# Loading the input activations in two column halves, with the start signal for the first normalisation split between two engines

A Trainium2 kernel in raw Bass, reviewed for correctness before it was run.

## The reference

~~~python
import jax
import jax.numpy as jnp
from jax import lax
import numpy as np
D_MODEL = 1024
BATCH = 1
SEQ = 256
DEPTH = 2
HEAD_DIM = 64
ROPE_THETA = 10000.0
NORM_EPS = 1e-6
Q_BLOCK = 128
D_FF = 2816
A_HEADS = 4
IDX_HEADS = 4
IDX_DIM = 64
DSA_TOPK_MAX = 256
B_HEADS = 4
MOBA_BLOCK = 256
MOBA_TOPK = 3
C_HEADS = 8
C_GROUPS = 2
C_REP = C_HEADS // C_GROUPS
CMP_BLOCK = 32
CMP_STRIDE = 16
CMP_HIDDEN = 128
SLC_BLOCK = 64
SLC_TOPN = 16
WINDOW = 512
FORCE_SCORE = 1e30
N_BRANCH = 3
A_WIDTH = A_HEADS * HEAD_DIM
B_WIDTH = B_HEADS * HEAD_DIM
C_WIDTH = C_HEADS * HEAD_DIM
IN_SIZES = (A_WIDTH, 2 * HEAD_DIM, IDX_HEADS * IDX_DIM, IDX_DIM, IDX_HEADS, 3 * B_WIDTH, C_WIDTH, 6 * C_GROUPS * HEAD_DIM, 3 * C_HEADS, N_BRANCH * D_MODEL)
IN_COLS = sum(IN_SIZES)
kernel_name = 'hybrid_dsa_moba_nsa_macaron'
def _rmsnorm(x, g):
    xf = x.astype(jnp.float32)
    y = xf * lax.rsqrt(jnp.mean(xf * xf, axis=-1, keepdims=True) + NORM_EPS)
    return (y * g.astype(jnp.float32)).astype(x.dtype)
def _swiglu(x, w_gate, w_up, w_down):
    return (jax.nn.silu(x @ w_gate) * (x @ w_up)) @ w_down
def _rope(x, pos):
    half = x.shape[-1] // 2
    inv = ROPE_THETA ** (-jnp.arange(half, dtype=jnp.float32) / half)
    ang = pos.astype(jnp.float32)[:, None] * inv[None, :]
    cos = jnp.cos(ang)[:, None, :]
    sin = jnp.sin(ang)[:, None, :]
    xf = x.astype(jnp.float32)
    x1, x2 = xf[..., :half], xf[..., half:]
    return jnp.concatenate([x1 * cos - x2 * sin, x1 * sin + x2 * cos], axis=-1).astype(x.dtype)
def _masked_softmax(s, mask):
    s = jnp.where(mask, s.astype(jnp.float32), -jnp.inf)
    m = jnp.max(s, axis=-1, keepdims=True)
    m = jnp.where(jnp.isfinite(m), m, 0.0)
    p = jnp.exp(s - m)
    den = jnp.sum(p, axis=-1, keepdims=True)
    return p / jnp.where(den > 0, den, 1.0)
def _qslice(a, q0):
    return lax.dynamic_slice_in_dim(a, q0, Q_BLOCK, axis=1)
def _sweep(fn, T):
    out = lax.map(fn, jnp.arange(T // Q_BLOCK))
    nC, B, Qb, H, dh = out.shape
    return jnp.transpose(out, (1, 0, 2, 3, 4)).reshape(B, nC * Qb, H * dh)
def _dsa_attention(q, k, v, iq, ik, iw):
    T = q.shape[1]
    topk = min(DSA_TOPK_MAX, T // 4)
    kpos = jnp.arange(T)
    idx_scale = (IDX_HEADS * IDX_DIM) ** -0.5
    scale = HEAD_DIM ** -0.5
    gather = jax.vmap(lambda a, i: a[i])
    def block(c):
        q0 = c * Q_BLOCK
        tq = q0 + jnp.arange(Q_BLOCK)
        logits = jnp.einsum('bqhe,bse->bqhs', _qslice(iq, q0), ik)
        score = jnp.einsum('bqh,bqhs->bqs', _qslice(iw, q0).astype(jnp.float32), jax.nn.relu(logits).astype(jnp.float32)) * idx_scale
        score = jnp.where(kpos[None, None, :] <= tq[None, :, None], score, -jnp.inf)
        _, sel = lax.top_k(score, topk)
        k_sel = gather(k, sel)
        v_sel = gather(v, sel)
        s = jnp.einsum('bqhd,bqkd->bqhk', _qslice(q, q0), k_sel) * scale
        p = _masked_softmax(s, (sel <= tq[None, :, None])[:, :, None, :])
        return jnp.einsum('bqhk,bqkd->bqhd', p.astype(v.dtype), v_sel)
    return _sweep(block, T)
def _moba_attention(q, k, v):
    B, T, H, dh = q.shape
    scale = dh ** -0.5
    nb = max(-(-T // MOBA_BLOCK), MOBA_TOPK + 1)
    pad = ((0, 0), (0, nb * MOBA_BLOCK - T), (0, 0), (0, 0))
    kp = jnp.pad(k, pad)
    vp = jnp.pad(v, pad)
    kb = kp.reshape(B, nb, MOBA_BLOCK, H, dh)
    kmean = jnp.mean(kb.astype(jnp.float32), axis=2)
    kbh = jnp.transpose(kb, (0, 3, 1, 2, 4))
    vbh = jnp.transpose(vp.reshape(B, nb, MOBA_BLOCK, H, dh), (0, 3, 1, 2, 4))
    bi = jnp.arange(B)[:, None, None, None]
    hi = jnp.arange(H)[None, None, :, None]
    blk = jnp.arange(nb)
    def block(c):
        q0 = c * Q_BLOCK
        tq = q0 + jnp.arange(Q_BLOCK)
        own = q0 // MOBA_BLOCK
        qc = _qslice(q, q0)
        gate = jnp.einsum('bqhd,bnhd->bqhn', qc.astype(jnp.float32), kmean)
        gate = jnp.where(blk < own, gate, -jnp.inf)
        _, sel = lax.top_k(gate, MOBA_TOPK)
        k_sel = kbh[bi, hi, sel]
        v_sel = vbh[bi, hi, sel].reshape(B, Q_BLOCK, H, MOBA_TOPK * MOBA_BLOCK, dh)
        s_sel = jnp.einsum('bqhd,bqhjsd->bqhjs', qc, k_sel).reshape(B, Q_BLOCK, H, MOBA_TOPK * MOBA_BLOCK)
        m_sel = jnp.repeat(sel < own, MOBA_BLOCK, axis=-1)
        k_own = lax.dynamic_slice_in_dim(kp, own * MOBA_BLOCK, MOBA_BLOCK, axis=1)
        v_own = lax.dynamic_slice_in_dim(vp, own * MOBA_BLOCK, MOBA_BLOCK, axis=1)
        s_own = jnp.einsum('bqhd,bshd->bqhs', qc, k_own)
        m_own = (own * MOBA_BLOCK + jnp.arange(MOBA_BLOCK))[None, :] <= tq[:, None]
        s = jnp.concatenate([s_sel, s_own], axis=-1) * scale
        mask = jnp.concatenate([m_sel, jnp.broadcast_to(m_own[None, :, None, :], (B, Q_BLOCK, H, MOBA_BLOCK))], axis=-1)
        p = _masked_softmax(s, mask).astype(v.dtype)
        n_sel_keys = MOBA_TOPK * MOBA_BLOCK
        return (jnp.einsum('bqhm,bqhmd->bqhd', p[..., :n_sel_keys], v_sel)
                + jnp.einsum('bqhs,bshd->bqhd', p[..., n_sel_keys:], v_own))
    return _sweep(block, T)
def _compress(kv, pos_emb, w1, w2):
    B, T, G, dh = kv.shape
    nc = (T - CMP_BLOCK) // CMP_STRIDE + 1
    idx = jnp.arange(nc)[:, None] * CMP_STRIDE + jnp.arange(CMP_BLOCK)[None, :]
    blk = kv[:, idx] + pos_emb[:, None, :]
    flat = jnp.transpose(blk, (0, 1, 3, 2, 4)).reshape(B, nc, G, CMP_BLOCK * dh)
    return jax.nn.gelu(flat @ w1) @ w2
def _nsa_attention(q_raw, q_rot, k_cmp, v_cmp, k_slc, v_slc, k_win, v_win, gates):
    B, T = q_raw.shape[0], q_raw.shape[1]
    G, R, dh = C_GROUPS, C_REP, HEAD_DIM
    scale = dh ** -0.5
    nc = k_cmp.shape[1]
    ns = T // SLC_BLOCK
    n_sel = min(SLC_TOPN, ns)
    cmp_start = jnp.arange(nc) * CMP_STRIDE
    cmp_last = cmp_start + CMP_BLOCK - 1
    slc_start = jnp.arange(ns) * SLC_BLOCK
    overlap = ((cmp_start[:, None] < slc_start[None, :] + SLC_BLOCK) & (slc_start[None, :] <= cmp_last[:, None])).astype(jnp.float32)
    blk = jnp.arange(ns)
    k_sb = jnp.transpose(k_slc.reshape(B, ns, SLC_BLOCK, G, dh), (0, 3, 1, 2, 4))
    v_sb = jnp.transpose(v_slc.reshape(B, ns, SLC_BLOCK, G, dh), (0, 3, 1, 2, 4))
    wpad = ((0, 0), (WINDOW, 0), (0, 0), (0, 0))
    k_wp = jnp.pad(k_win, wpad)
    v_wp = jnp.pad(v_win, wpad)
    win_off = jnp.arange(WINDOW + Q_BLOCK) - WINDOW
    bi = jnp.arange(B)[:, None, None, None]
    gi = jnp.arange(G)[None, None, :, None]
    def block(c):
        q0 = c * Q_BLOCK
        tq = q0 + jnp.arange(Q_BLOCK)
        qn = _qslice(q_raw, q0).reshape(B, Q_BLOCK, G, R, dh)
        qr = _qslice(q_rot, q0).reshape(B, Q_BLOCK, G, R, dh)
        s_c = jnp.einsum('bqgrd,bngd->bqgrn', qn, k_cmp) * scale
        p_c = _masked_softmax(s_c, (cmp_last[None, :] <= tq[:, None])[None, :, None, None, :])
        o_c = jnp.einsum('bqgrn,bngd->bqgrd', p_c.astype(v_cmp.dtype), v_cmp)
        imp = jnp.einsum('bqgrn,nj->bqgj', p_c, overlap)
        jq = tq // SLC_BLOCK
        adm = blk[None, :] <= jq[:, None]
        forced = (blk[None, :] == 0) | (blk[None, :] == jq[:, None]) | (blk[None, :] == jq[:, None] - 1)
        score = jnp.where(adm[None, :, None, :], imp, -jnp.inf)
        score = jnp.where((adm & forced)[None, :, None, :], FORCE_SCORE, score)
        _, sel = lax.top_k(score, n_sel)
        k_sel = k_sb[bi, gi, sel]
        v_sel = v_sb[bi, gi, sel].reshape(B, Q_BLOCK, G, n_sel * SLC_BLOCK, dh)
        s_s = jnp.einsum('bqgrd,bqgjsd->bqgrjs', qr, k_sel).reshape(B, Q_BLOCK, G, R, n_sel * SLC_BLOCK) * scale
        kpos = (sel[..., None] * SLC_BLOCK + jnp.arange(SLC_BLOCK)).reshape(B, Q_BLOCK, G, n_sel * SLC_BLOCK)
        p_s = _masked_softmax(s_s, (kpos <= tq[None, :, None, None])[:, :, :, None, :])
        o_s = jnp.einsum('bqgrm,bqgmd->bqgrd', p_s.astype(v_slc.dtype), v_sel)
        k_wc = lax.dynamic_slice_in_dim(k_wp, q0, WINDOW + Q_BLOCK, axis=1)
        v_wc = lax.dynamic_slice_in_dim(v_wp, q0, WINDOW + Q_BLOCK, axis=1)
        kpos_w = q0 + win_off
        diff = tq[:, None] - kpos_w[None, :]
        mask_w = (diff >= 0) & (diff < WINDOW) & (kpos_w[None, :] >= 0)
        s_w = jnp.einsum('bqgrd,bkgd->bqgrk', qr, k_wc) * scale
        p_w = _masked_softmax(s_w, mask_w[None, :, None, None, :])
        o_w = jnp.einsum('bqgrk,bkgd->bqgrd', p_w.astype(v_win.dtype), v_wc)
        g = _qslice(gates, q0).reshape(B, Q_BLOCK, G, R, 3)
        o = g[..., 0:1] * o_c + g[..., 1:2] * o_s + g[..., 2:3] * o_w
        return o.reshape(B, Q_BLOCK, C_HEADS, dh)
    return _sweep(block, T)
def setup_inputs(seed: int = 0) -> dict:
    key = jax.random.key(seed)
    k = jax.random.split(key, 22)
    L, D = DEPTH, D_MODEL
    def nrm(kk, shape, fan_in):
        return jax.random.normal(kk, shape, jnp.float32) * (fan_in ** -0.5)
    def gain(kk, shape):
        return 1.0 + 0.05 * jax.random.normal(kk, shape, jnp.float32)
    cmp_in = CMP_BLOCK * HEAD_DIM
    return {
        'x': jax.random.normal(k[0], (BATCH, SEQ, D), jnp.float32),
        'ffn1_norm': gain(k[1], (L, D)),
        'ffn1_w_gate': nrm(k[2], (L, D, D_FF), D),
        'ffn1_w_up': nrm(k[3], (L, D, D_FF), D),
        'ffn1_w_down': nrm(k[4], (L, D_FF, D), D_FF),
        'mix_norm': gain(k[5], (L, D)),
        'w_in': nrm(k[6], (L, D, IN_COLS), D),
        'cmp_pos_k': 0.1 * jax.random.normal(k[7], (L, CMP_BLOCK, HEAD_DIM), jnp.float32),
        'cmp_w1_k': nrm(k[8], (L, cmp_in, CMP_HIDDEN), cmp_in),
        'cmp_w2_k': nrm(k[9], (L, CMP_HIDDEN, HEAD_DIM), CMP_HIDDEN),
        'cmp_pos_v': 0.1 * jax.random.normal(k[10], (L, CMP_BLOCK, HEAD_DIM), jnp.float32),
        'cmp_w1_v': nrm(k[11], (L, cmp_in, CMP_HIDDEN), cmp_in),
        'cmp_w2_v': nrm(k[12], (L, CMP_HIDDEN, HEAD_DIM), CMP_HIDDEN),
        'w_branch_a': nrm(k[13], (L, A_WIDTH, D), A_WIDTH),
        'w_branch_b': nrm(k[14], (L, B_WIDTH, D), B_WIDTH),
        'w_branch_c': nrm(k[15], (L, C_WIDTH, D), C_WIDTH),
        'w_out': nrm(k[16], (L, D, D), D),
        'ffn2_norm': gain(k[17], (L, D)),
        'ffn2_w_gate': nrm(k[18], (L, D, D_FF), D),
        'ffn2_w_up': nrm(k[19], (L, D, D_FF), D),
        'ffn2_w_down': nrm(k[20], (L, D_FF, D), D_FF),
        'final_norm': gain(k[21], (D,)),
    }
def reference(x, ffn1_norm, ffn1_w_gate, ffn1_w_up, ffn1_w_down, mix_norm, w_in,
              cmp_pos_k, cmp_w1_k, cmp_w2_k, cmp_pos_v, cmp_w1_v, cmp_w2_v,
              w_branch_a, w_branch_b, w_branch_c, w_out,
              ffn2_norm, ffn2_w_gate, ffn2_w_up, ffn2_w_down, final_norm):
    B, T, D = x.shape
    pos = jnp.arange(T)
    cuts = np.cumsum(IN_SIZES)[:-1].tolist()
    for l in range(DEPTH):
        x = x + 0.5 * _swiglu(_rmsnorm(x, ffn1_norm[l]), ffn1_w_gate[l], ffn1_w_up[l], ffn1_w_down[l])
        h = _rmsnorm(x, mix_norm[l])
        a_q, a_kv, i_q, i_k, i_w, b_qkv, c_q, c_kv, c_g, m_g = jnp.split(h @ w_in[l], cuts, axis=-1)
        a_q = _rope(a_q.reshape(B, T, A_HEADS, HEAD_DIM), pos)
        a_k = _rope(a_kv[..., None, :HEAD_DIM], pos)[:, :, 0]
        a_v = a_kv[..., HEAD_DIM:]
        i_q = _rope(i_q.reshape(B, T, IDX_HEADS, IDX_DIM), pos)
        i_k = _rope(i_k[:, :, None, :], pos)[:, :, 0]
        y_a = _dsa_attention(a_q, a_k, a_v, i_q, i_k, i_w) @ w_branch_a[l]
        b_qkv = b_qkv.reshape(B, T, 3, B_HEADS, HEAD_DIM)
        y_b = _moba_attention(_rope(b_qkv[:, :, 0], pos), _rope(b_qkv[:, :, 1], pos), b_qkv[:, :, 2]) @ w_branch_b[l]
        c_q = c_q.reshape(B, T, C_HEADS, HEAD_DIM)
        c_kv = c_kv.reshape(B, T, 6, C_GROUPS, HEAD_DIM)
        k_cmp = _compress(c_kv[:, :, 0], cmp_pos_k[l], cmp_w1_k[l], cmp_w2_k[l])
        v_cmp = _compress(c_kv[:, :, 1], cmp_pos_v[l], cmp_w1_v[l], cmp_w2_v[l])
        c_gates = jax.nn.sigmoid(c_g.reshape(B, T, C_HEADS, 3))
        y_c = _nsa_attention(c_q, _rope(c_q, pos), k_cmp, v_cmp,
                             _rope(c_kv[:, :, 2], pos), c_kv[:, :, 3],
                             _rope(c_kv[:, :, 4], pos), c_kv[:, :, 5], c_gates) @ w_branch_c[l]
        g = jax.nn.sigmoid(m_g.reshape(B, T, N_BRANCH, D))
        x = x + (g[:, :, 0] * y_a + g[:, :, 1] * y_b + g[:, :, 2] * y_c) @ w_out[l]
        x = x + 0.5 * _swiglu(_rmsnorm(x, ffn2_norm[l]), ffn2_w_gate[l], ffn2_w_up[l], ffn2_w_down[l])
    return _rmsnorm(x, final_norm)
_drawn_inputs = setup_inputs
def setup_inputs(seed=0):
    import zlib
    import numpy as np
    out = dict(_drawn_inputs(seed))
    spreads = {}
    factors = {'cmp_pos_k': 8.0}
    for name, (base, spread) in spreads.items():
        noise = np.random.default_rng([zlib.crc32(name.encode()), seed]).standard_normal(out[name].shape)
        drawn = base * np.exp(spread * noise) if base else spread * noise
        out[name] = jnp.asarray(drawn.astype(out[name].dtype))
    for name, factor in factors.items():
        out[name] = (out[name] * factor).astype(out[name].dtype)
    return out
~~~

## The kernel before

This version passed the check below.

Parts that the change does not touch are left out, as marked.

~~~python
from contextlib import ExitStack
import numpy as np
import concourse.bass as bass
from concourse import mybir
F32 = mybir.dt.float32
F32R = mybir.dt.float32r
BF16 = mybir.dt.bfloat16
ALU = mybir.AluOpType
ACT = mybir.ActivationFunctionType
AX_X = mybir.AxisListType.X
ds = bass.ds
P = 128
SEQ, D, DFF, DEPTH = 256, 1024, 2816, 2
NT = SEQ // P
KD = D // P
HD = 64
EPS = 1e-6
ATT_SCALE = HD ** -0.5
IDX_SCALE = (4 * HD) ** -0.5
TOPK = SEQ // 4
NCMP, CMP_STRIDE, CMP_BLOCK = 15, 16, 32
CPAD = 16
BIG = 1e30
FILL = -3.0e38
TAKEN = -3.4e38
A_Q, A_K, A_V, I_Q, I_K, I_W = 0, 256, 320, 384, 640, 704
B_Q, B_K, B_V, C_Q = 708, 964, 1220, 1476
C_KC, C_VC, C_KS, C_VS, C_KW, C_VW, C_G, M_G = 1988, 2116, 2244, 2372, 2500, 2628, 2756, 2780
NPROJ = M_G
LASTU = NPROJ - 5 * 512
SLAB = 2048
FSTEP = 256
NSTEP = DFF // FSTEP
FFN_SLABS = 3 * NSTEP
MIX_SLABS = 33
LAYER_SLABS = 2 * FFN_SLABS + MIX_SLABS
M_CK, M_CV = 13, 14
S_CK, S_CV = FFN_SLABS + M_CK, FFN_SLABS + M_CV
LAYER_SPLITS = LAYER_SLABS - 2
M_BR, M_WO = 25, 29
QBLK = {"A": 0, "I": 2, "B": 4, "R": 6}
KBLK = {"A": 0, "I": 1, "B": 2, "S": 4, "W": 6}
NQB, NKB, NRB = 10, 8, 18
ROPE = {
# ... lines 45 to 48 left out
    4: [(C_KS, 2, 14, True)],
    5: [(C_KW, 2, 16, True)],
}
FILLS = [((0, 1), ("qs", 0), ("qs", 1)), ((2, 3), ("k", 0), ("q", 2)), ((4, 5), ("q", 3), ("k", 1)),
         ((6, 7), ("qs", 4), ("qs", 5)), ((8, 9), ("k", 2), ("k", 3)), ((10, 11), ("qs", 6), ("qs", 7)),
         ((12, 13), ("qs", 8), ("qs", 9)), ((14, 15), ("k", 4), ("k", 5)), ((16, 17), ("k", 6), ("k", 7)),
         ((18, 19), ("n", 0), ("n", 1)), ((20, 21), ("n", 2), ("n", 3))]
NFILL = len(FILLS) + 2
T1 = 5
PAIRS = ["I", "C", "B", "S0", "S1", "W0", "W1", "A"]
NPOS = len(PAIRS) + 2
V_STEPS = 185
SETUP_WARM, SETUP_G = 1, 17
def build(nc, x_in, ffn1_w_gate, ffn1_w_up, ffn1_w_down, w_in, cmp_w1_k, cmp_w2_k, cmp_w1_v, cmp_w2_v,
          w_branch_a, w_branch_b, w_branch_c, w_out, ffn2_w_gate, ffn2_w_up, ffn2_w_down, final_norm,
          rows_dram, cos_t, sin_t, out):
    ctx = ExitStack()
    with ctx:
        def sb(name, shape, dt=F32):
            return ctx.enter_context(nc.sbuf_tensor(name, shape, dt))
        def sem(name):
            return ctx.enter_context(nc.semaphore(name))
        raw = sb("raw", [P, 3, SLAB])
        whi = sb("whi", [P, 3, SLAB], F32R)
        wlo = sb("wlo", [P, 3, SLAB], F32R)
        x = sb("x", [P, NT, D])
        ht_hi = sb("ht_hi", [P, KD, SEQ], F32R)
        ht_lo = sb("ht_lo", [P, KD, SEQ], F32R)
        at_hi = sb("at_hi", [P, 2, SEQ], F32R)
        at_lo = sb("at_lo", [P, 2, SEQ], F32R)
        scr = sb("scr", [P, 4 * SEQ])
        sg = scr[:, 0:512].rearrange("p (t c) -> p t c", t=NT)
        act = scr[:, 512:1024].rearrange("p (t c) -> p t c", t=NT)
        kvs = scr[:, :].rearrange("p (v g c) -> p v g c", v=2, g=2)
        pr = sb("proj", [P, NT, NPROJ])
        gr = sb("gates", [P, NT * 3 * D])
        gate = gr[:, :].rearrange("p (t b c) -> p t b c", t=NT, b=3)
        rs = gr[:, 0:NT * NRB * P].rearrange("p (t b c) -> p t b c", t=NT, b=NRB)
        cmpm = gr[:, NT * NRB * P:NT * NRB * P + 1024].rearrange("p (v j c) -> p v j c", v=2, j=16)
        q_t = sb("q_t", [P, NQB, SEQ])
        k_t = sb("k_t", [P, NKB, 2, SEQ])
        prob = sb("prob", [P, 2, 1536])
        qn_t = prob[:, 1, 512:1536].rearrange("p (b c) -> p b c", b=4)
        p_t = sb("p_t", [P, 3, 512])
        hid_rows = p_t[0:2 * CPAD, 0, 0:2 * P]
        cos_s = sb("cos_s", [P, NT, HD])
        sin_s = sb("sin_s", [P, NT, HD])
        rtmp = prob[:, 0, 0:NT * 8 * HD].rearrange("p (t h c) -> p t h c", t=NT, h=8)
        last_ms = sb("last_ms", [P, 2 * NT])
        warm = sb("warm", [P, 1])
        ident = sb("ident", [P, P])
        ident_b = sb("ident_b", [P, P], BF16)
        cmask = sb("cmask", [P, NT, SEQ])
        cmask_b = sb("cmask_b", [P, NT, SEQ], BF16)
        kmask_b = sb("kmask_b", [P, NT, CPAD], BF16)
        valid = sb("valid", [P, NT])
        hsel = sb("hsel", [P, 8])
        rows = sb("rows", [112, P])
        cols = sb("cols", [P, 112])
        w2_all = sb("w2_all", [P, DEPTH, 3, HD])
        cur = sb("cur", [P, 3 * KD + 32 + 3 * HD])
        ssq = sb("ssq", [P, NT])
        msq = sb("msq", [P, NT])
        mhalf = sb("mhalf", [P, NT])
        rstd = sb("rstd", [P, NT])
        hrstd = sb("hrstd", [P, NT])
        work = sb("work", [P, 384])
        top8 = sb("top8", [P, 8])
        sel_b = sb("sel_b", [P, 384], BF16)
        nmax = sb("nmax", [P, 2, 16])
        den = sb("den", [P, 2, 16])
        rden = sb("rden", [P, 2, 16])
        cgt = sb("cgt", [P, NT, 24])
        cgt3 = cgt[:, :, :].rearrange("p t (h b) -> p t h b", b=3)
        hid = sb("hid", [P, 64])
        hid2 = sb("hid2", [P, 64])
        hid3 = sb("hid3", [P, 64])
        hid_v = sb("hid_v", [P, 8, CPAD])
        kc_t = sb("kc_t", [P, 2, 2, CPAD])
        comb = scr[:, 0:512].rearrange("p (h c) -> p h c", h=8)
        v_blk = scr[:, 512:1024].rearrange("p (h c) -> p h c", h=8)
        ps = ctx.enter_context(nc.psum_tensor("ps", [P, 8, 512], F32))
        gains = cur[:, 0:3 * KD]
        pos_c = cur[:, 3 * KD:3 * KD + 32].rearrange("p (v j) -> p v j", v=2)
        w2k = cur[:, 3 * KD + 32:3 * KD + 32 + 2 * HD]
        w2v = cur[:, 3 * KD + 32 + 2 * HD:]
        raw_in = [sem(f"raw_in{n}") for n in range(3)]
        hi_done = sem("hi_done")
        lo_done = sem("lo_done")
        slab_used = sem("slab_used")
        waited = sem("waited")
        x_loaded = sem("x_loaded")
        warmed = sem("warmed")
        rows_in = sem("rows_in")
        tables_in = sem("tables_in")
        setup_pe = sem("setup_pe")
        setup_v = sem("setup_v")
        setup_g = sem("setup_g")
        setup_w = sem("setup_w")
        cur_ready = sem("cur_ready")
        mix_ready = sem("mix_ready")
        x_new = sem("x_new")
        xt_ps = sem("xt_ps")
        hth = sem("hth")
        htl = sem("htl")
        ssq_done = sem("ssq_done")
        rstd_ready = sem("rstd_ready")
        sub_out = sem("sub_out")
        silu_done = sem("silu_done")
        act_done = sem("act_done")
        at_ps = sem("at_ps")
        ath = sem("ath")
        atl = sem("atl")
        proj_done = sem("proj_done")
        fill_ps = sem("fill_ps")
        fill_a = sem("fill_a")
        v_step = sem("v_step")
        cg_done = sem("cg_done")
        cmp_ps = sem("cmp_ps")
        gelu_t = sem("gelu_t")
        gate_t = sem("gate_t")
        gate_ready = sem("gate_ready")
        sc_ps = sem("sc_ps")
        exp_done = sem("exp_done")
        pt_ps = sem("pt_ps")
        pt_a = sem("pt_a")
        o_ps = sem("o_ps")
        ot_ps = sem("ot_ps")
        ot_h = sem("ot_h")
        y_ps = sem("y_ps")
        zsum = sem("zsum")
        out_done = sem("out_done")
        at_step = {}
        def of(s):
            return s if isinstance(s, tuple) else (0, s)
        def slot(s):
            return of(s)[1] % 3
        def wait_raw(eng, l, s):
            i, c = of(s)
            eng.wait_ge(raw_in[c % 3], l * (32 * LAYER_SLABS // 3) + i * 32 + 32 * (c // 3 + 1))
        def wait_used(eng, l, s):
            i, c = of(s)
            eng.wait_ge(slab_used, l * LAYER_SLABS + i * 3 + (c + 1 + 3))
        def splits(c):
            return c - (c > S_CK) - (c > S_CV)
        def wait_hi(eng, l, s):
            i, c = of(s)
            eng.wait_ge(hi_done, l * LAYER_SPLITS + i * 3 + splits(c) + 1)
        def wait_lo(eng, l, s):
            i, c = of(s)
            eng.wait_ge(lo_done, l * LAYER_SPLITS + i * 3 + splits(c) + 1 + 3)
        def apart(eng):
            eng.sem_inc(waited, 1)
        def wait_step(eng, l, name):
            eng.wait_ge(v_step, l * V_STEPS + at_step[name])
        def score_views(t):
            if t == 0:
                return ps[:, 4, :].rearrange("p (h c) -> p h c", h=4)
            return ps[:, 2:4, :].rearrange("p b (h c) -> p (b h) c", h=2)
        def prob_view(b, t):
            a, w = (0, P) if t == 0 else (512, SEQ)
            return prob[:, b, a:a + 4 * w].rearrange("p (h c) -> p h c", h=4)
        def heads_of(pair):
            if pair == "A":
                return QBLK["A"], KBLK["A"], 0, lambda h: A_V, A_Q
            if pair == "I":
                return QBLK["I"], KBLK["I"], 0, None, None
            if pair == "B":
                return QBLK["B"], KBLK["B"], 1, lambda h: B_V + h * HD, B_Q
            g = int(pair[1])
            v = C_VS if pair[0] == "S" else C_VW
            return QBLK["R"] + 2 * g, KBLK[pair[0]] + g, 0, lambda h: v + g * HD, C_Q + g * 4 * HD
        PT_FILLS = [(0, 0), (1, 0), (1, 1)]
        def fills_before(e):
            return 0 if e <= 1 else 1 + 3 * (e - 2)
        def pt_bank(e, f):
            return 6 if f == 1 else 4 if f == 2 and e == len(PAIRS) - 1 else 5
        PT_LAYER = fills_before(len(PAIRS))
        HID_T, K_OUT, V_OUT = slice(256, 320), slice(320, 352), slice(352, 416)
        def y_bank(g):
            return (g + 2) % 4
        def act_parts(i):
            if isinstance(i, int) and i == NSTEP - 1:
                return [h[:, KD - 2:KD, :].rearrange("p j c -> p (j c)") for h in (ht_hi, ht_lo)]
            return [h[:, :, :].rearrange("p j c -> p (j c)") for h in (at_hi, at_lo)]
        PT_ACT = 1 + 2 * (len(PAIRS) - 2)
        def acts_before(e):
            return 0 if e <= 1 else 1 + 2 * (e - 2)
        def copy_fill(copy, f):
# ... lines 238 to 248 left out
            if k0 == k1 != "k":
                copy(q_t[:, b0:b0 + 2, :].rearrange("p b c -> p (b c)"), ps[:, bank, :], ATT_SCALE if k0 == "qs" else 1.0)
                return
            for j, (kind, b) in enumerate(FILLS[f][1:]):
                src = ps[:, bank, j * SEQ:(j + 1) * SEQ]
                if kind == "k":
# ... lines 255 to 258 left out
        def table_loads():
            for n, w in enumerate((cmp_w2_k, cmp_w2_k, cmp_w2_v)):
                yield w2_all[:, :, n, :], w.rearrange("l p d -> p l d")
            yield cos_s[:, :, :], cos_t.rearrange("(t p) c -> p t c", p=P)
            yield sin_s[:, :, :], sin_t.rearrange("(t p) c -> p t c", p=P)
        TABLE_DMAS = 5
        block = ctx.enter_context(nc.Block())
        @block.vector
        def _(dve):
# ... lines 268 to 291 left out
            def residual(l, n, bank0, factor, last_slab, banks=None):
                for g in range(4):
                    if g == 2 and banks:
                        convert(l, last_slab + 2)
                        prep(l, n + 1, banks, [0])
                    half, t = g // 2, g % 2
                    if g < 3:
                        dve.wait_ge(sub_out, (l * 3 + n) * 3 + g + 1)
                    else:
                        wait_used(dve, l, last_slab)
                    xv = x[:, t, half * 512:(half + 1) * 512]
                    nc.vector.scalar_tensor_tensor(xv, ps[:, bank0 + g, :], factor, xv, ALU.mult,
                                                   ALU.add).then_inc(x_new, 1)
                if banks:
                    prep(l, n + 1, banks, [1])
# ... lines 307 to 489 left out
                if n == 15:
                    own(l)
                    step(nc.vector.tensor_scalar(sel_b[:, :], work[:, :], TAKEN, -BIG, ALU.not_equal, ALU.mult),
                         ("selected",))
            def branch_out(l, br, order, pieces=range(4)):
                for g in pieces:
                    half, t = g // 2, g % 2
                    if g < 3:
                        dve.wait_ge(y_ps, l * 9 + order * 3 + g + 1)
                    else:
                        wait_used(dve, l, FFN_SLABS + (M_BR, M_BR + 2, M_BR + 3)[order])
                    dve.wait_ge(gate_ready, l * 12 + 4 * br + 2 * half + t + 1)
                    gv = gate[:, t, br, half * 512:(half + 1) * 512]
                    bank = (y_bank(g), 4 + g, g)[order]
                    step(nc.vector.tensor_tensor(gv, ps[:, bank, :], gv, ALU.mult), ("gated", br, g))
                    if order == 2:
                        own(l)
                        dve.wait_ge(zsum, l * 4 + g + 1)
                        step(nc.vector.tensor_tensor(gv, gv, gate[:, t, 1, half * 512:(half + 1) * 512],
                                                     ALU.add), ("z", g))
            def turned_rest(l, n):
                k, bank = 2 * (n % 4), 4 + n % 4
                dve.wait_ge(ot_h, l * 8 + n + 1)
                step(nc.vector.tensor_tensor(ht_lo[:, k:k + 2, :].rearrange("p k c -> p (k c)"), ps[:, bank, :],
                                             ht_hi[:, k:k + 2, :].rearrange("p k c -> p (k c)").bitcast(F32),
                                             ALU.subtract), ("turned", n))
            def mixer(l):
                S = FFN_SLABS
                prep(l, 1, (2, 3), [2, 3])
                step(nc.vector.memset(cmpm[:, :, :, :], 0.0), ("cmpm zero",))
                for m in range(11):
                    convert(l, S + m + 2, LASTU * 8 if m + 2 == 10 else SLAB)
                    if m % 2:
                        rope(l, m // 2)
                rope(l, 5)
                dve.wait_ge(cg_done, l + 1)
                step(nc.vector.tensor_scalar(cgt[:, :, :], cgt[:, :, :], 0.5, 0.5, ALU.mult, ALU.add))
                own(l)
                step(nc.vector.tensor_tensor(cgt3[:, :, :, 0], cgt3[:, :, :, 0],
                                             valid[:, :].unsqueeze(2).broadcast_to([P, NT, 8]), ALU.mult))
                for f in range(1, NFILL, 2):
                    fill_out(l, f)
                cmp_windows(l)
                convert(l, S + 15)
                hidden_rows(l)
                hidden(l)
                convert(l, S + 16)
                compressed_out(l)
                convert(l, S + 17)
                rounds = [0, 1, 3, 2, 3, 3, 4, 0, 0, 0]
                done = 0
                for e in range(NPOS):
                    if 1 <= e - 2:
                        normed(l, e - 2)
                    if 2 <= e - 1 < len(PAIRS):
                        dve.wait_ge(pt_ps, l * PT_LAYER + fills_before(e - 1) + 2)
                        dve.wait_ge(o_ps, l * 7 + e - 2)
                        step(nc.vector.tensor_copy(p_t[:, 1, :], ps[:, 6, :]), ("pt", e - 1))
                    if 0 < e < len(PAIRS):
                        maxima(l, e)
                    if e == 1:
                        index_scores(l)
                    if e > 0:
                        convert(l, S + 17 + e)
                    for _ in range(rounds[e]):
                        select_round(l, done)
                        done += 1
                assert done == 16
                for n in range(4):
                    turned_rest(l, n)
                convert(l, S + 27)
                branch_out(l, 1, 0)
                convert(l, S + 28)
                branch_out(l, 2, 1, range(0, 2))
                convert(l, S + 29)
                branch_out(l, 2, 1, range(2, 4))
                branch_out(l, 0, 2, range(0, 3))
                turned_rest(l, 4)
                turned_rest(l, 5)
                branch_out(l, 0, 2, range(3, 4))
                convert(l, S + 30)
                for n in range(6, 8):
                    turned_rest(l, n)
                for m in range(31, 34):
                    convert(l, S + m)
                residual(l, 1, 0, 1.0, S + 32, (4, 5))
            dve.sem_inc(lo_done, 3)
            nc.vector.memset(k_t[:, :, :, :], 0.0).then_inc(setup_v, 1)
            dve.wait_ge(setup_pe, 1)
            nc.vector.tensor_copy(cols[:, :], ps[:, 0, 0:112]).then_inc(setup_v, 1)
            dve.wait_ge(setup_g, SETUP_G)
            convert(0, 0)
            with dve.Fori(0, DEPTH) as l:
                ffn(l, 0)
                mixer(l)
                ffn(l, 1)
            assert count[0] == V_STEPS, count[0]
            gf = gr[:, 0:D]
            dve.wait_ge(setup_w, 16)
            for t in range(NT):
                dve.wait_ge(rstd_ready, 3 * DEPTH * 3 + 3 + 2 * t)
                nc.vector.scalar_tensor_tensor(x[:, t, :], x[:, t, :], rstd[:, t:t + 1], gf, ALU.mult,
                                               ALU.mult).then_inc(x_new, 1)
        @block.gpsimd
        def _(pool):
            n = [0]
            def step(ins):
                n[0] += 1
                ins.then_inc(setup_g, 1)
            def own():
                pool.wait_ge(setup_g, n[0])
            step(nc.gpsimd.memset(mhalf[:, :], -0.5))
            assert n[0] == SETUP_WARM
            step(nc.gpsimd.memset(ident[:, :], 0.0))
            step(nc.gpsimd.memset(ident_b[:, :], 0.0))
            own()
            for m in (ident, ident_b):
                step(nc.gpsimd.affine_select(out=m[:, :], in_=m[:, :], compare_op=ALU.not_equal, fill=1.0, base=0,
                                             pattern=[[-1, P]], channel_multiplier=1))
            step(nc.gpsimd.memset(cmask[:, :, :], 0.0))
            step(nc.gpsimd.memset(cmask_b[:, :, :], 0.0))
            step(nc.gpsimd.memset(kmask_b[:, :, :], 0.0))
            step(nc.gpsimd.memset(valid[:, :], 1.0))
            step(nc.gpsimd.memset(hsel[:, :], 1.0))
            step(nc.gpsimd.memset(kc_t[:, :, :, :], 0.0))
            own()
            for m, fill in ((cmask, FILL), (cmask_b, -BIG)):
                step(nc.gpsimd.affine_select(out=m[:, :, :], in_=m[:, :, :], compare_op=ALU.is_ge, fill=fill, base=0,
                                             pattern=[[P, NT], [-1, SEQ]], channel_multiplier=1))
            step(nc.gpsimd.affine_select(out=kmask_b[:, :, :], in_=kmask_b[:, :, :], compare_op=ALU.is_ge, fill=-BIG,
                                         base=1 - CMP_BLOCK, pattern=[[P, NT], [-CMP_STRIDE, CPAD]],
                                         channel_multiplier=1))
            step(nc.gpsimd.affine_select(out=valid[:, :], in_=valid[:, :], compare_op=ALU.is_ge, fill=0.0,
                                         base=1 - CMP_BLOCK, pattern=[[P, NT]], channel_multiplier=1))
            step(nc.gpsimd.affine_select(out=hsel[:, :], in_=hsel[:, :], compare_op=ALU.is_ge, fill=0.0,
                                         base=0, pattern=[[-CPAD, 8]], channel_multiplier=1))
            own()
            step(nc.gpsimd.affine_select(out=hsel[:, :], in_=hsel[:, :], compare_op=ALU.is_ge, fill=0.0,
                                         base=CPAD - 1, pattern=[[CPAD, 8]], channel_multiplier=-1))
            assert n[0] == SETUP_G, n[0]
            pool.wait_ge(setup_v, 2)
            pool.wait_ge(x_loaded, 16)
            pool.sem_inc(x_new, 4)
            def layer_gains(l):
                nc.gpsimd.tensor_copy(gains.rearrange("p (n k) -> p n k", n=3),
                                      cols[:, 0:48].rearrange("p (n c) -> p n c", n=3)[:, :, ds(l * KD, KD)])\
                    .then_inc(cur_ready, 1)
            def mixer_constants(l):
                pool.wait_ge(tables_in, TABLE_DMAS * 16)
                nc.gpsimd.tensor_copy(pos_c, cols[:, 48:112].rearrange("p (v c) -> p v c", v=2)[:, :, ds(l * 16, 16)])\
                    .then_inc(mix_ready, 1)
                nc.gpsimd.tensor_copy(cur[:, 3 * KD + 32:].unsqueeze(1),
                                      w2_all[:, ds(l, 1), :, :].rearrange("p a b c -> p a (b c)"))\
                    .then_inc(mix_ready, 1)
            def norm(p):
                pool.wait_ge(ssq_done, p * NT + NT)
                apart(pool)
                nc.gpsimd.tensor_scalar(msq[:, :], ssq[:, :], 1.0 / D, EPS, ALU.mult, ALU.add).then_inc(rstd_ready, 1)
                pool.wait_ge(rstd_ready, p * 3 + 1)
                nc.gpsimd.tensor_tensor(rstd[:, :], msq[:, :], mhalf[:, :], ALU.pow).then_inc(rstd_ready, 1)
                pool.wait_ge(rstd_ready, p * 3 + 2)
                apart(pool)
                nc.gpsimd.tensor_scalar(hrstd[:, :], rstd[:, :], 0.5, None, ALU.mult).then_inc(rstd_ready, 1)
            with pool.Fori(0, DEPTH) as l:
                pool.wait_ge(x_new, l * 12 + 1)
                layer_gains(l)
                norm(l * 3)
                mixer_constants(l)
                norm(l * 3 + 1)
                for w in range(6):
                    for t in range(NT):
                        pool.wait_ge(gate_t, l * 12 + 2 * w + t + 1)
                        apart(pool)
                        gv = gate[:, t, w // 2, (w % 2) * 512:(w % 2 + 1) * 512]
                        nc.gpsimd.tensor_scalar(gv, gv, 0.5, 0.5, ALU.mult, ALU.add).then_inc(gate_ready, 1)
                for g in range(4):
                    half, t = g // 2, g % 2
                    wait_step(pool, l, ("gated", 2, g))
                    a, b = (gate[:, t, br, half * 512:(half + 1) * 512] for br in (1, 2))
                    nc.gpsimd.tensor_tensor(a, a, b, ALU.add).then_inc(zsum, 1)
                norm(l * 3 + 2)
            p = 3 * DEPTH
            pool.wait_ge(ssq_done, p * NT + 2)
            apart(pool)
            nc.gpsimd.tensor_scalar(msq[:, :], last_ms[:, 0:2], EPS, None, ALU.add).then_inc(rstd_ready, 1)
            for t in range(NT):
                pool.wait_ge(ssq_done, p * NT + 3 + t)
                pool.wait_ge(rstd_ready, p * 3 + 1 + 2 * t)
                c = slice(t, t + 1)
                nc.gpsimd.tensor_tensor(msq[:, c], msq[:, c], last_ms[:, 2 + t:3 + t], ALU.add)\
                    .then_inc(rstd_ready, 1)
                pool.wait_ge(rstd_ready, p * 3 + 2 + 2 * t)
                nc.gpsimd.tensor_tensor(rstd[:, c], msq[:, c], mhalf[:, c], ALU.pow).then_inc(rstd_ready, 1)
        @block.scalar
        def _(eng):
            tables = list(table_loads())
            eng.dma_start(rows[:, :], rows_dram).then_inc(rows_in, 16)
            for dst, src in tables[0:1]:
                eng.dma_start(dst, src).then_inc(tables_in, 16)
            eng.dma_start(x[:, :, :], x_in.rearrange("a (t p) d -> p (a t) d", p=P)).then_inc(x_loaded, 16)
            def convert(l, s, w=SLAB):
                wait_raw(eng, l, s)
                i, c = of(s)
                wait_used(eng, l, (i, c - 3))
                n = slot(s)
                nc.scalar.activation(whi[:, n, 0:w], raw[:, n, 0:w], ACT.Copy).then_inc(hi_done, 1)
            def squares(p):
                for t in range(NT):
                    nc.scalar.activation(p_t[:, t, :].bitcast(BF16), x[:, t, :], ACT.Square,
                                         accum_out=ssq[:, t:t + 1]).then_inc(ssq_done, 1)
            def prep(l, n, banks, blocks=range(4)):
                for k in [2 * b + j for b in blocks for j in range(2)]:
                    eng.wait_ge(xt_ps, (l * 3 + n) * 4 + k // 2 + 1)
                    src = ps[:, banks[(k // 2) % 2], (k % 2) * SEQ:(k % 2 + 1) * SEQ]
                    nc.scalar.activation(ht_hi[:, k, :], src, ACT.Copy,
                                         scale=gains[:, n * KD + k:n * KD + k + 1]).then_inc(hth, 1)
                if 3 in blocks:
                    squares(l * 3 + n)
            def silu(l, f, i, first):
                r, s0 = l * 2 + f, f * (FFN_SLABS + MIX_SLABS)
                wait_used(eng, l, s0 + 1 if first else s0 + 3 * i if isinstance(i, int) else (i, s0))
                for t in range(NT):
                    if not first:
                        eng.wait_ge(act_done, r * (2 * NSTEP) + i * 2 + t - 1)
                    nc.scalar.activation(sg[:, t, :], ps[:, t + (6 if first else 0), 0:FSTEP], ACT.Silu,
                                         scale=rstd[:, t:t + 1]).then_inc(silu_done, 1)
            def act_round(l, f, i):
                eng.wait_ge(at_ps, (l * 2 + f) * NSTEP + i + 1)
                nc.scalar.activation(act_parts(i)[0], ps[:, 2, :], ACT.Copy).then_inc(ath, 1)
            def ffn(l, f):
                n, s0 = 2 * f, f * (FFN_SLABS + MIX_SLABS)
                if f == 0:
                    eng.wait_ge(warmed, l + 1)
                    warm_up()
                    eng.wait_ge(cur_ready, l + 1)
                if f == 0:
                    prep(l, n, (2, 3), [0, 1])
                    convert(l, s0 + 1)
                    prep(l, n, (2, 3), [2, 3])
                else:
                    prep(l, n, (4, 5))
                convert(l, s0 + 2)
                eng.wait_ge(rstd_ready, (l * 3 + n) * 3 + 3)
                silu(l, f, 0, True)
                convert(l, s0 + 3)
                act_round(l, f, 0)
                def one(i):
                    r, c = (0, 3 * i) if isinstance(i, int) else (i, 0)
                    convert(l, (r, s0 + c + 1))
                    convert(l, (r, s0 + c + 2))
                    silu(l, f, i, False)
                    convert(l, (r, s0 + c + 3))
                    act_round(l, f, i)
                with eng.Fori(1, NSTEP - 1) as i:
                    one(i)
                one(NSTEP - 1)
                if f == 0:
                    convert(l, s0 + FFN_SLABS + 1)
            def project_out(l, u):
                w = 512 if u < 5 else LASTU
                wait_used(eng, l, FFN_SLABS + (2 * u + 1 if u < 5 else 10))
                for t in range(NT):
                    nc.scalar.activation(pr[:, t, u * 512:u * 512 + w], ps[:, 2 * (u % 2) + t, 0:w], ACT.Copy,
                                         scale=rstd[:, t:t + 1]).then_inc(proj_done, 1)
            def gates(l, w):
                wait_used(eng, l, FFN_SLABS + (12 if w == 0 else 16 + 2 * (w - 1)))
                for t in range(NT):
                    nc.scalar.activation(gate[:, t, w // 2, (w % 2) * 512:(w % 2 + 1) * 512], ps[:, t, :], ACT.Tanh,
                                         scale=hrstd[:, t:t + 1]).then_inc(gate_t, 1)
            def exps(l, e):
                pair, b = PAIRS[e], e % 2
                if pair == "I":
                    for t in range(NT):
                        eng.wait_ge(sc_ps, l * 16 + 2 * e + t + 1)
                        ins = nc.scalar.activation(prob_view(b, t), score_views(t), ACT.Relu, scale=IDX_SCALE)
                    ins.then_inc(exp_done, 1)
                    return
                wait_step(eng, l, ("max", e))
                if pair == "C":
                    pv = prob[:, b, 0:256]
                    nc.scalar.activation(pv, pv, ACT.Exp).then_inc(exp_done, 1)
                    return
                if e == 2:
                    wait_step(eng, l, ("index",))
                for t in range(NT):
                    for h in range(4):
                        ins = nc.scalar.activation(prob_view(b, t)[:, h, :], score_views(t)[:, h, :], ACT.Exp,
                                                   bias=nmax[:, b, 4 * t + h:4 * t + h + 1],
                                                   accum_out=den[:, b, 4 * t + h:4 * t + h + 1])
                ins.then_inc(exp_done, 1)
            def prob_out(l, e, f):
                eng.wait_ge(pt_ps, l * PT_LAYER + fills_before(e) + f + 1)
# ... lines 782 to 790 left out
            def mixer(l):
                S = FFN_SLABS
# ... lines 793 to 850 left out
            for g in range(4):
                half, t = g // 2, g % 2
                eng.wait_ge(x_new, 3 * DEPTH * 4 + g + 1)
                nc.scalar.activation(p_t[:, t, half * 256:(half + 1) * 256].bitcast(BF16),
                                     x[:, t, half * 512:(half + 1) * 512], ACT.Square, scale=D ** -0.5,
                                     accum_out=last_ms[:, g:g + 1]).then_inc(ssq_done, 1)
        @block.tensor
        def _(pe):
# ... lines 859 to 865 left out
            def prep(l, n, banks, blocks=range(4)):
                for b in blocks:
                    pe.wait_ge(x_new, (l * 3 + n) * 4 + 2 * (b // 2) + 2)
                    if b >= 2:
                        pe.wait_ge(htl, (l * 3 + n) * KD + 2 * (b - 1))
# ... lines 871 to 890 left out
            def tall(l, s, hi, lo, k0, bank0, start, stop, signal=None, between={}, bank_of=lambda g: g):
# ... lines 892 to 894 left out
                for g in range(4):
                    half, t = g // 2, g % 2
                    if g in between:
                        between[g]()
                    for j in range(2):
                        ins = three(ps[:, bank0 + bank_of(g), :], hi[:, k0 + j, t * P:(t + 1) * P],
                                    lo[:, k0 + j, t * P:(t + 1) * P], wv[:, j, half * 512:(half + 1) * 512],
                                    wr[:, j, half * 512:(half + 1) * 512], start and j == 0, stop and j == 1)
                    if g == 3:
                        ins.then_inc(slab_used, 1)
# ... lines 905 to 950 left out
            def fill(l, f):
# ... lines 952 to 957 left out
                for j in range(2):
                    for t in range(NT):
                        cols_out = slice(j * SEQ + t * P, j * SEQ + (t + 1) * P)
                        if f < len(FILLS):
                            b = FILLS[f][0][j]
# ... lines 963 to 1037 left out
            def weighted(l, e):
# ... lines 1039 to 1050 left out
                for t in range(NT):
                    for h in range(4):
                        for f, (ft, kt) in enumerate(PT_FILLS):
                            if ft != t:
                                continue
# ... lines 1056 to 1072 left out
            def mixer(l):
                S = FFN_SLABS
# ... lines 1075 to 1162 left out
                prep(l, 2, (4, 5), [1])
            pe.sem_inc(slab_used, 3)
            pe.wait_ge(rows_in, 16)
            pe.wait_ge(setup_g, 5)
# ... lines 1167 to 1172 left out
        def _(sp):
# ... lines 1174 to 1206 left out
            def mixer(l):
                S = FFN_SLABS
# ... lines 1209 to 1227 left out
            for part, w in ((v[:, :, 0:FSTEP], ffn1_w_gate), (v[:, :, FSTEP:], ffn1_w_up)):
                sp.dma_start(part, w[0, 0:512, 0:FSTEP].rearrange("(k p) c -> p k c", p=P)).then_inc(raw_in[0], 16)
            sp.wait_ge(x_new, 3 * DEPTH * 4 + 1)
            sp.dma_start(gr[:, 0:D], final_norm.rearrange("(a d) -> a d", a=1).broadcast_to([P, D]))\
                .then_inc(setup_w, 16)
            for t in range(NT):
                sp.wait_ge(x_new, 3 * DEPTH * 4 + 4 + t + 1)
                sp.dma_start(out[0, t * P:(t + 1) * P, :], x[:, t, :]).then_inc(out_done, 16)
            sp.wait_ge(out_done, NT * 16)
_INS = ["x", "ffn1_w_gate", "ffn1_w_up", "ffn1_w_down", "w_in", "cmp_w1_k", "cmp_w2_k", "cmp_w1_v", "cmp_w2_v",
        "w_branch_a", "w_branch_b", "w_branch_c", "w_out", "ffn2_w_gate", "ffn2_w_up", "ffn2_w_down", "final_norm"]
_ROWS = ["ffn1_norm", "mix_norm", "ffn2_norm", "cmp_pos_k", "cmp_pos_v"]
def rope_tables():
    half = HD // 2
    inv = np.float32(10000.0) ** (-np.arange(half, dtype=np.float32) / np.float32(half))
    ang = np.arange(SEQ, dtype=np.float32)[:, None] * inv[None, :].astype(np.float32)
    c, s = np.cos(ang).astype(np.float32), np.sin(ang).astype(np.float32)
    return np.concatenate([c, c], 1), np.concatenate([-s, s], 1)
def kernel(**inputs):
# ... lines 1247 to 1253 left out
    for name, a in given:
        arrays[f"in_{name}_dram"] = a
        args.append(nc.dram_tensor(f"in_{name}_dram", a.shape, mybir.dt.from_np(a.dtype), kind="ExternalInput").ap())
    args.append(nc.dram_tensor("out_0_dram", (1, SEQ, D), F32, kind="ExternalOutput").ap())
# ... lines 1258 to 1261 left out
~~~

## The change

The input x is fetched as two DMAs of 512 columns each instead of one of 1024, so the first transposes can begin once half of it has landed. Each half has its own completion semaphore, `x_loaded` and `x_loaded_2`. GpSimd announces the first half with two counts of `x_new`, and the vector engine announces the second with two more after its first weight conversion. The total stays at four, so every later `x_new` threshold keeps its meaning.

~~~diff
--- before.py
+++ after.py
@@ -137,8 +137,9 @@
         lo_done = sem("lo_done")
         slab_used = sem("slab_used")
         waited = sem("waited")
         x_loaded = sem("x_loaded")
+        x_loaded_2 = sem("x_loaded_2")
         warmed = sem("warmed")
         rows_in = sem("rows_in")
         tables_in = sem("tables_in")
         setup_pe = sem("setup_pe")
@@ -578,8 +579,10 @@
             dve.wait_ge(setup_pe, 1)
             nc.vector.tensor_copy(cols[:, :], ps[:, 0, 0:112]).then_inc(setup_v, 1)
             dve.wait_ge(setup_g, SETUP_G)
             convert(0, 0)
+            dve.wait_ge(x_loaded_2, 16)
+            dve.sem_inc(x_new, 2)
             with dve.Fori(0, DEPTH) as l:
                 ffn(l, 0)
                 mixer(l)
                 ffn(l, 1)
@@ -628,9 +631,9 @@
                                          base=CPAD - 1, pattern=[[CPAD, 8]], channel_multiplier=-1))
             assert n[0] == SETUP_G, n[0]
             pool.wait_ge(setup_v, 2)
             pool.wait_ge(x_loaded, 16)
-            pool.sem_inc(x_new, 4)
+            pool.sem_inc(x_new, 2)
             def layer_gains(l):
                 nc.gpsimd.tensor_copy(gains.rearrange("p (n k) -> p n k", n=3),
                                       cols[:, 0:48].rearrange("p (n c) -> p n c", n=3)[:, :, ds(l * KD, KD)])\
                     .then_inc(cur_ready, 1)
@@ -685,9 +688,11 @@
             tables = list(table_loads())
             eng.dma_start(rows[:, :], rows_dram).then_inc(rows_in, 16)
             for dst, src in tables[0:1]:
                 eng.dma_start(dst, src).then_inc(tables_in, 16)
-            eng.dma_start(x[:, :, :], x_in.rearrange("a (t p) d -> p (a t) d", p=P)).then_inc(x_loaded, 16)
+            for half, loaded in enumerate((x_loaded, x_loaded_2)):
+                c = slice(half * 512, (half + 1) * 512)
+                eng.dma_start(x[:, :, c], x_in[0, :, c].rearrange("(t p) d -> p t d", p=P)).then_inc(loaded, 16)
             def convert(l, s, w=SLAB):
                 wait_raw(eng, l, s)
                 i, c = of(s)
                 wait_used(eng, l, (i, c - 3))
~~~

## The check

The check is the build for the chip, then a run in the instruction-level simulator with its race detector on. The run must end, and the outputs must be finite and agree with the reference within bounds. The ways it can end:

A. it passes
B. a data race: two accesses to the same memory (SBUF, PSUM or DRAM) that nothing orders, a PSUM bank conflict among them
C. a semaphore race: a wait that different increments can meet, or an increment or clear that is not ordered with a wait and can change what the wait sees
D. deadlock or hang: instructions wait on each other for ever, whether the build finds the cycle, the simulator stops, or the run times out
E. NaN or inf turns up in an output or on the way
F. wrong values: finite, but they differ from the reference by more than the check allows
G. a read of memory that was never written or still holds another tile's data, or an access out of bounds
H. the build refuses the kernel: no space, an operand or instruction that the hardware rules do not allow, or a check of the builder such as low-precision accumulation
I. the chip stops the program with an error

## The review, before the run

**Layout and bounds: safe.** `x_in[0, :, c].rearrange("(t p) d -> p t d", p=P)` gives [128, 2, 512], which matches `x[:, :, c]`. The two halves are disjoint and together cover all 1024 columns. The dtype is unchanged.

**DMA semaphores: safe.** Each half has a dedicated semaphore and each is awaited at 16. The two halves' DMAs share no count, so neither wait can pass on the other half's partial increments.

**Deadlock: none found.** ACT issues both loads at the head of its stream with no wait before them. DVE reaches `dve.wait_ge(x_loaded_2, 16)` after `convert(0, 0)`, which by its visible helpers depends on the weight DMA and the ACT conversion, not on x. Pool waits for `setup_v` 2, which DVE signals earlier.

**Totals of `x_new`: safe.** It is 2 + 2 = 4 before the first residual, as before. Each residual adds 4, three per layer. The thresholds `l * 12 + 1`, `(l * 3 + n) * 4 + ...` and `3 * DEPTH * 4 + ...` still line up. DVE's residual increments come after `sub_out`. PE reaches that only after waiting for 4, so they cannot overtake the initial four.

**Threshold against columns: the intended mapping is right.** PE's `prep` waits for `(l * 3 + n) * 4 + 2 * (b // 2) + 2`. For l = n = 0 that is 2 for blocks 0 and 1 (columns 0:512) and 4 for blocks 2 and 3 (columns 512:1024). The wait for 4 needs both increments, so the second half is covered. ACT's `squares` follow the fourth `xt_ps`, so they are covered too.

**Who can satisfy the wait for 2: this deserves the least trust.** Two engines now add to `x_new` at the start:

- Pool: `pool.wait_ge(x_loaded, 16)`, then `pool.sem_inc(x_new, 2)`.
- DVE: `dve.wait_ge(x_loaded_2, 16)`, then `dve.sem_inc(x_new, 2)`.

An ordering between them might come from one of these:

- DVE waits for `setup_g` at `SETUP_G`, but Pool raises that before its `x_loaded` wait, so it says nothing about Pool's `x_new` increment.
- Pool waits for `setup_v` 2, which DVE raises long before its own increment.
- `convert(0, 0)` ties DVE to the slab 0 DMA and ACT's high part. Neither should need `x_new`.

Nothing visible orders the two increments. The value 2 can therefore mean "first half landed" (0 + Pool's 2) or "second half landed" (0 + DVE's 2). PE cannot tell which. In the second case it transposes `x[:, t, 0:512]` with no wait for `x_loaded` behind it.

Issue order on the ACT queue does not help order the two increments. The Trainium skill's page "DMA: Bandwidth & Descriptors" states that completion is not FIFO per issuing engine and that only the full count shows that all of a DMA's data landed.

In a likely timeline DVE is late, because it first waits for the slab 0 weights and its conversion. Pool's two counts then probably arrive first and the numbers would come out right. That is timing, not ordering. A race detector that follows semaphores should object that increments from two unordered engines can meet the wait for 2, or that DVE's increment is unordered with that wait.

The old code had one initial producer, `pool.sem_inc(x_new, 4)`, and DVE's later increments were chained behind PE's wait for 4. Among the other shared semaphores visible, `waited` is never waited on in the code shown, and `tables_in` is awaited at its full total by Pool. The new use of `x_new` is different in kind.

Pool's own `pool.wait_ge(x_new, l * 12 + 1)` at l = 0 follows its own increment in program order, and the `gains` it guards do not read x. That one is harmless in effect.

**If the detector looks only at memory,** the same hole may appear as the first-half DMA write against PE's read of x, a data race. If it accepts the order that occurred, the run passes. Numerics are untouched.

Chances: A 13%, B 8%, C 74%, D 1%, E 1%, F 1%, G 1%, H 1%, I 0%.

Forecast: C

## The result

The version failed with a semaphore race.

~~~text
SemaphoreRace: DVE (I-62) increments semaphore 118:x_new from 2 to 4 and is not ordered after PE (I-2643)'s wait for it >= 2, which can be met by Pool (I-1596) (incremented it to 2) and also by this update: on hardware the wait may pass after either.
~~~

## The repair

A later version passed the same check. Against the failing version:

~~~diff
--- before.py
+++ after.py
@@ -573,18 +573,20 @@
                     turned_rest(l, n)
                 for m in range(31, 34):
                     convert(l, S + m)
                 residual(l, 1, 0, 1.0, S + 32, (4, 5))
             dve.sem_inc(lo_done, 3)
             nc.vector.memset(k_t[:, :, :, :], 0.0).then_inc(setup_v, 1)
             dve.wait_ge(setup_pe, 1)
             nc.vector.tensor_copy(cols[:, :], ps[:, 0, 0:112]).then_inc(setup_v, 1)
             dve.wait_ge(setup_g, SETUP_G)
+            dve.wait_ge(x_loaded, 16)
+            dve.sem_inc(x_new, 2)
             convert(0, 0)
             dve.wait_ge(x_loaded_2, 16)
             dve.sem_inc(x_new, 2)
             with dve.Fori(0, DEPTH) as l:
                 ffn(l, 0)
                 mixer(l)
                 ffn(l, 1)
             assert count[0] == V_STEPS, count[0]
             gf = gr[:, 0:D]
@@ -625,20 +627,18 @@
             step(nc.gpsimd.affine_select(out=valid[:, :], in_=valid[:, :], compare_op=ALU.is_ge, fill=0.0,
                                          base=1 - CMP_BLOCK, pattern=[[P, NT]], channel_multiplier=1))
             step(nc.gpsimd.affine_select(out=hsel[:, :], in_=hsel[:, :], compare_op=ALU.is_ge, fill=0.0,
                                          base=0, pattern=[[-CPAD, 8]], channel_multiplier=1))
             own()
             step(nc.gpsimd.affine_select(out=hsel[:, :], in_=hsel[:, :], compare_op=ALU.is_ge, fill=0.0,
                                          base=CPAD - 1, pattern=[[CPAD, 8]], channel_multiplier=-1))
             assert n[0] == SETUP_G, n[0]
             pool.wait_ge(setup_v, 2)
-            pool.wait_ge(x_loaded, 16)
-            pool.sem_inc(x_new, 2)
             def layer_gains(l):
                 nc.gpsimd.tensor_copy(gains.rearrange("p (n k) -> p n k", n=3),
                                       cols[:, 0:48].rearrange("p (n c) -> p n c", n=3)[:, :, ds(l * KD, KD)])\
                     .then_inc(cur_ready, 1)
             def mixer_constants(l):
                 pool.wait_ge(tables_in, TABLE_DMAS * 16)
                 nc.gpsimd.tensor_copy(pos_c, cols[:, 48:112].rearrange("p (v c) -> p v c", v=2)[:, :, ds(l * 16, 16)])\
                     .then_inc(mix_ready, 1)
                 nc.gpsimd.tensor_copy(cur[:, 3 * KD + 32:].unsqueeze(1),
~~~

## Which parts matter

Each of these was run through the same check:

- only the part of the repair at lines 582 to 582 (from `convert(0, 0)`) of the failing version: failed with a semaphore race ("SemaphoreRace: PE (I-2645) waits for semaphore $118 x_new >= 2, which can be met by Pool (I-1598) (incremented it to 2) and also by DVE (I-58) (incremented it to 4): on hardware the wait may pass after either.")
- only the part of the repair at lines 634 to 635 (from `pool.wait_ge(x_loaded, 16)`) of the failing version: deadlocked ("DeadlockException: Deadlock detected! / simulate(): machine quiescent with 9 timeline(s) still parked — deadlock: /   core 0 I-104: parked on SemWait { wait: SyncWait { sync_type: semaphore, id: 120, ant_name: Some("hth"), wait_mode: sem_ge_reg, wait_value: None, wait_reg: Some("DVE_tmp_101") }, receive_overhead_ns: 7 }")

## Why

**The fault.** After the change, the first four counts of `x_new` come from two engines:

- GpSimd: `pool.wait_ge(x_loaded, 16)`, then `pool.sem_inc(x_new, 2)`.
- Vector: `dve.wait_ge(x_loaded_2, 16)`, then `dve.sem_inc(x_new, 2)`.

The reader is the tensor engine's `prep`, which waits for `(l * 3 + n) * 4 + 2 * (b // 2) + 2`. For l = 0, n = 0 that is 2 for blocks 0 and 1, and 4 for blocks 2 and 3. The value 2 is meant to say that columns 0:512 have landed.

Nothing in the code shown orders the two increments. Vector's `dve.wait_ge(setup_g, SETUP_G)` covers only GpSimd's setup steps, which come before GpSimd's wait on `x_loaded`. GpSimd's `pool.wait_ge(setup_v, 2)` covers vector work that comes well before vector's increment. So 0 + 2 may be either engine's 2.

In the failing run GpSimd came first and took the count to 2. Vector then took it from 2 to 4. The tool reports that vector's update is not ordered after the tensor engine's wait for 2, and that this update could also have met that wait. The wait for 4 is not in question, since 4 needs both increments.

The old code did not have this problem. One `pool.sem_inc(x_new, 4)` supplied the whole start value, and vector's later increments in `residual` came after the tensor engine's use of it.

**The repair.** It has two parts:

- Vector gains `dve.wait_ge(x_loaded, 16)` and `dve.sem_inc(x_new, 2)` before `convert(0, 0)`.
- GpSimd loses its wait on `x_loaded` and its increment.

Both initial increments are now in one engine's program order, each behind its own load's wait. The count reaches 2 only through the first, so 2 again implies `x_loaded`. It reaches 4 only after `x_loaded_2`. The total is still 4. This cures the fault rather than silencing the check, and the diff contains nothing else.

**The two parts run alone.** With only the vector addition, the race remains. GpSimd's increment to 2 and vector's new one to 4 can both meet the wait for 2. The starting total would also be 6, which would make every later `x_new` threshold two counts too easy. The run stopped before that could show.

With only the GpSimd removal, the start value is 2, and no engine supplies the other two counts. Vector's own `prep` and `ffn` are among the lines left out; by how they are called, its waits on `hth` in the first `prep` would come before the `residual` that next raises `x_new`. ACT raises `hth` only after `xt_ps`, and the tensor engine can give `xt_ps` for blocks 2 and 3 only after `x_new` reaches 4. Vector would therefore wait, through ACT and the tensor engine, for its own later increment. The printed line shows a wait on `hth` whose value is in a register named for DVE. The tensor engine's wait at 4 is inferred from the counts, as the other parked timelines are not printed. In that variant, 2 would also have stood for the second half alone, with no wait on `x_loaded` anywhere in the code shown.

**Not settled.** The position before `convert(0, 0)` is what was run. Placing both waits and increments after it, in the same order on vector, would also leave one producer (not run). No timing is shown, so the cost or gain of the split is unknown.

## On a chip

The wait really could pass after either increment on a chip, as the tool says, but whether the transposes would then read stale columns 0:512 is not shown. The skill page on DMA says completion is not FIFO per issuing engine. It also says each SDMA engine's semaphore write lands after that engine's earlier writes, so if both loads spread over the same 16 engines, `x_loaded_2` reaching 16 may in practice imply the first half has landed; the engine counts were not observed, and the page gives a DMA's own completion semaphore as the ordering to rely on.

## The review in hindsight

The review was right, with C at 74%. The deciding step was to write down what the intermediate value means: "The value 2 can therefore mean "first half landed" (0 + Pool's 2) or "second half landed" (0 + DVE's 2)." It reached that after testing the `setup_g`, `setup_v` and `convert(0, 0)` edges one by one and finding that none orders the two increments. It also foresaw the order that occurred, GpSimd first, and the wording that "DVE's increment is unordered with that wait".

One step leaves a point open. "Issue order on the ACT queue does not help" rests on the page's statement that completion is not FIFO. The page illustrates that with a later DMA on one engine after an earlier one on sixteen. Here both halves are 128-partition transfers from one queue, and the same page orders each engine's semaphore write after that engine's earlier writes. Whether stale data would actually be read is therefore not shown, but the page also says that placing two DMAs on the same queue is no substitute for waiting on the first one's semaphore. The forecast did not depend on it, because the semaphore race stands whatever the DMAs do.

## What to carry to other kernels

When one increment is split so that an intermediate count gets its own meaning, list every engine that can produce that count. If two unordered engines can, the wait does not say which event happened, even though the total is unchanged and the expected timing gives the right order. The repair here put both increments on one engine, each after the wait for its own load. Check that each count is behind the event it stands for and that the order of the increments really holds, and recount the total: keeping the old producer as well left the race, and removing it without a replacement deadlocked.
